# A change to a kernel

A Trainium2 kernel in raw Bass. Each change is traced through the code before it is run; then its result is given, and at the end why.

## The inputs

From the reference program:

~~~python
D_MODEL = 1024
BATCH = 1
SEQ = 1024
DEPTH = 1
DEC_BATCH = 8
DEC_SEQ = 8
PAST_LEN = 256
PAGE_SIZE = 128
ATT_WIDTH = D_MODEL // 2
SSM_WIDTH = D_MODEL - ATT_WIDTH
HEAD_DIM = 64
V_DIM = 2 * HEAD_DIM
N_HEADS = ATT_WIDTH // V_DIM
SSM_GROUP = 16
N_SSM_GROUPS = SSM_WIDTH // SSM_GROUP
SSM_STATE = 64
N_EXPERTS = 16
N_EXPERT_GROUPS = 4
EXPERTS_PER_GROUP = N_EXPERTS // N_EXPERT_GROUPS
TOP_K = 2
D_EXPERT = 512
Q_BLOCK = 128
DN_ALPHA = (2 * DEPTH) ** 0.25
DN_BETA = (8 * DEPTH) ** -0.25
LN_EPS = 1e-5
RMS_EPS = 1e-5
kernel_name = "hymba_s5_diffattn_moe_deepnorm_step"
~~~

The reference program's inputs, by name, type and shape:

~~~text
x_prompt: float32 [1, 1024, 1024]
x_sample: float32 [8, 8, 1024]
cache_k: float32 [1, 20, 128, 4, 128]
cache_v: float32 [1, 20, 128, 4, 128]
state_ssm_re: float32 [1, 8, 32, 64]
state_ssm_im: float32 [1, 8, 32, 64]
page_table: int32 [8, 2]
w_in: float32 [1, 1024, 2048]
w_out: float32 [1, 1024, 1024]
ln1_g: float32 [1, 1024]
ln1_b: float32 [1, 1024]
ln2_g: float32 [1, 1024]
ln2_b: float32 [1, 1024]
lambda_q1: float32 [1, 64]
lambda_k1: float32 [1, 64]
lambda_q2: float32 [1, 64]
lambda_k2: float32 [1, 64]
subln_g: float32 [1, 128]
ssm_lambda_re: float32 [1, 32, 64]
ssm_lambda_im: float32 [1, 32, 64]
ssm_log_dt: float32 [1, 32]
ssm_b_re: float32 [1, 32, 64, 16]
ssm_b_im: float32 [1, 32, 64, 16]
ssm_c_re: float32 [1, 32, 16, 64]
ssm_c_im: float32 [1, 32, 16, 64]
ssm_d: float32 [1, 512]
ssm_w_glu: float32 [1, 512, 512]
ssm_b_glu: float32 [1, 512]
router_w: float32 [1024, 16]
router_bias: float32 [16]
moe_w_gate: float32 [1, 16, 1024, 512]
moe_w_up: float32 [1, 16, 1024, 512]
moe_w_down: float32 [1, 16, 512, 1024]
~~~

## The kernel

This version passes the check below. Parts that the changes do not touch are left out, as marked.

~~~python
from contextlib import ExitStack
import numpy as np
import concourse.bass as bass
from concourse import mybir
F32 = mybir.dt.float32
I32 = mybir.dt.int32
F32R = mybir.dt.float32r
U32 = mybir.dt.uint32
ALU = mybir.AluOpType
ACT = mybir.ActivationFunctionType
AX = mybir.AxisListType
P = 128
D = 1024
KD = D // P
SEQ = 1024
NB_DEC, T_DEC = 8, 8
NS = NB_DEC * T_DEC
N = SEQ + NS
QB = SEQ // P
NBLK = QB + 1
H = 4
DH = 64
W = 512
PAGE = 128
NPG = 2
PAST = NPG * PAGE
NPOOL = 20
L = 8
CH = SEQ // L
# ... lines 30 to 35 left out
NEG = -1.0e30
EPS = 1e-5
ALPHA = 2.0 ** 0.25
# ... lines 39 to 45 left out
def rows(b):
    return P if b < QB else NS
def semaphores(nc, stage):
    taken = []
    stage.callback(nc.all_engine_barrier, sem_only=True)
    stage.callback(lambda: nc.clear_and_free_semaphores(taken))
    def sem(name):
        taken.append(nc.alloc_semaphore(name))
        return taken[-1]
# ... lines 55 to 57 left out
        self.eng, self.sem, self.n = eng, sem, 0
# ... lines 59 to 62 left out
def project(nc, io, s):
# ... lines 64 to 72 left out
        return rows(kind[1]) if kind[0] in ("v", "kn") else P
# ... lines 74 to 77 left out
    with ExitStack() as c:
        sb = lambda n, sh, dt=F32: c.enter_context(nc.sbuf_tensor(n, sh, dt))
        sem = semaphores(nc, c)
# ... lines 81 to 84 left out
        bank = [c.enter_context(nc.psum_tensor(f"pa{i}", [P, 512], F32)) for i in range(8)]
        x_in = [sem(f"x_in{i}") for i in range(3)]
# ... lines 87 to 115 left out
        with nc.Block() as block:
            @block.sync
            def _(sp):
                sp.dma_start(s.ident[:, :], io["c_ident"]).then_inc(id_in, 16)
                for b in range(NBLK):
# ... lines 121 to 124 left out
                    sp.dma_start(xn[b % 3][0:rows(b), :], src).then_inc(x_in[b % 3], 16)
# ... lines 126 to 149 left out
            def _(pe):
                pe.wait_ge(id_in, 16)
                def turn(b):
                    pe.wait_ge(x_in[b % 3], 16 * (b // 3 + 1))
# ... lines 154 to 196 left out
            def _(dve):
                def keep_xt(b):
                    dve.wait_ge(xt_made, b + 1)
                    r = rows(b)
                    for half in range(2):
                        src = bank[4 + 2 * (b % 2) + half][:, :].rearrange("p (k t) -> p k t", k=4)[:, :, 0:r]
                        last = nc.vector.tensor_copy(xT[:, 4 * half:4 * half + 4, b * P:b * P + r], src)
                    last.then_inc(xt_kept, 1)
                keep_xt(0)
                for i in range(len(tiles)):
                    if i + 1 < NBLK:
                        keep_xt(i + 1)
                    if i % 2 == 0:
                        empty(dve, i, lambda o, a, m: nc.vector.tensor_scalar(o, a, m, None, ALU.mult)) \
                            .then_inc(v_kept, 1)
            @block.scalar
            def _(act):
                wv = io["w_in"][0].rearrange("(p k) n -> p k n", k=KD)
                act.dma_start(wi[0][:, :, :], wv[:, :, 3 * W:4 * W]).then_inc(w_in[0], 16)
                for i in range(1, len(tiles), 2):
                    empty(act, i, lambda o, a, m: nc.scalar.activation(o, a, ACT.Copy, scale=m)) \
                        .then_inc(a_kept, 1)
def attend(nc, io, s):
    steps = [(h, i) for h in range(H) for i in range(QB)]
    with ExitStack() as c:
        sb = lambda n, sh, dt=F32: c.enter_context(nc.sbuf_tensor(n, sh, dt))
        sem = semaphores(nc, c)
        bias = sb("bias", [P, H, SEQ])
        S = [[sb(f"S{k}{j}", [P, SEQ]) for j in range(2)] for k in range(2)]
        Ex = [[sb(f"Ex{k}{j}", [P, SEQ]) for j in range(2)] for k in range(2)]
# ... lines 227 to 238 left out
        psS = [c.enter_context(nc.psum_tensor(f"psS{k}", [P, SEQ], F32)) for k in range(2)]
        psT = c.enter_context(nc.psum_tensor("psT", [P, SEQ], F32))
        psO = [c.enter_context(nc.psum_tensor(f"psO{k}", [P, 512], F32)) for k in range(2)]
        bias_in = [sem(f"bias_in{h}") for h in range(H)]
        lm_in, lm_sum, lm_exp, tab_in, k_in = sem("lm_in"), sem("lm_sum"), sem("lm_exp"), sem("tab_in"), sem("kc_in")
        scored, biased, negated, exped, lam_seq = sem("scored"), sem("biased"), sem("negated"), sem("exped"), sem("lam_seq")
        mixed, turned, turned_kept, summed, out_kept, squared, r_seq = (sem(n) for n in (
            "mixed", "turned", "turned_kept", "summed", "out_kept", "squared", "r_seq"))
        with nc.Block() as block:
            @block.sync
            def _(sp):
                for h in range(H):
                    sp.dma_start(bias[:, h, :], io["c_bias"][:, h, :]).then_inc(bias_in[h], 16)
                    if h == 0:
                        for n, name in enumerate(("lambda_q1", "lambda_k1", "lambda_q2", "lambda_k2")):
                            sp.dma_start(lmv[:, n, :], io[name].to_broadcast([P, DH])).then_inc(lm_in, 16)
                sp.dma_start(s.ptab[:, :], io["page_table"].rearrange("(o b) n -> o (b n)", o=1)).then_inc(tab_in, 16)
                sp.wait_ge(tab_in, 16)
                load_pages(sp, io, s, "cache_k", s.kc, k_in)
                sp.wait_ge(k_in, 16 * NB_DEC * NPG)
            def scores(pe, n):
                h, i = steps[n]
                nk = (i + 1) * P
                for j in range(2):
                    if n >= 1:
                        pe.wait_ge(biased, 2 * (n - 1) + j + 1)
                    for a in range(0, nk, 512):
                        m = min(512, nk - a)
                        last = pe.matmul(psS[j][:, a:a + m], s.qT[DH * j:DH * j + DH, h, i * P:(i + 1) * P],
                                         s.kT[DH * j:DH * j + DH, h, a:a + m], start=True, stop=True)
                    last.then_inc(scored, 1)
# ... lines 270 to 277 left out
            def values(pe, n):
                h, i = steps[n]
                pe.wait_ge(turned_kept, n + 1)
                if n >= 2:
                    pe.wait_ge(out_kept, n - 1)
                for j in range(i + 1):
                    last = pe.matmul(psO[n % 2][:, 0:P], wT[n % 2][:, j * P:(j + 1) * P],
                                     s.v[:, j, h * P:(h + 1) * P], start=(j == 0), stop=(j == i))
                last.then_inc(summed, 1)
            @block.tensor
            def _(pe):
                scores(pe, 0)
                scores(pe, 1)
                for n in range(len(steps)):
                    if n + 2 < len(steps):
                        scores(pe, n + 2)
                    turn(pe, n)
                    if n >= 1:
                        values(pe, n - 1)
                values(pe, len(steps) - 1)
            @block.vector
            def _(dve):
# ... lines 300 to 311 left out
                def add_bias(n):
                    h, i = steps[n]
                    nk = (i + 1) * P
                    if i == 0:
                        dve.wait_ge(bias_in[h], 16)
                    for j in range(2):
                        dve.wait_ge(scored, 2 * n + j + 1)
                        if n >= 2:
                            dve.wait_ge(exped, 2 * (n - 2) + j + 1)
                        nc.vector.tensor_tensor_reduce(
                            S[n % 2][j][:, 0:nk], psS[j][:, 0:nk], bias[:, h, (QB - 1 - i) * P:], 1.0, NEG,
                            ALU.add, ALU.max, mx[:, n, j:j + 1]).then_inc(biased, 1)
                    dve.wait_ge(biased, 2 * n + 2)
                    nc.vector.tensor_scalar(nm[:, n, :], mx[:, n, :], -1.0, None, ALU.mult).then_inc(negated, 1)
                def mix(n):
                    h, i = steps[n]
                    nk = (i + 1) * P
                    dve.wait_ge(exped, 2 * n + 2)
# ... lines 330 to 336 left out
                    nc.vector.scalar_tensor_tensor(w[n % 2][:, 0:nk], Ex[n % 2][1][:, 0:nk], cf[:, n:n + 1],
                                                   Ex[n % 2][0][:, 0:nk], ALU.mult, ALU.add).then_inc(mixed, 1)
# ... lines 339 to 346 left out
                for n in range(len(steps)):
                    mix(n)
                    if n + 2 < len(steps):
                        add_bias(n + 2)
# ... lines 351 to 354 left out
            def square(act, n):
# ... lines 356 to 359 left out
                nc.scalar.activation(sq[:, :], s.o[:, i, h * P:(h + 1) * P], ACT.Square,
                                     accum_out=s.ss[:, i, h:h + 1]).then_inc(squared, 1)
            @block.scalar
            def _(act):
                act.wait_ge(lm_sum, 1)
                nc.scalar.activation(lme[:, :], lms[:, :], ACT.Exp).then_inc(lm_exp, 1)
                def exps(n):
                    h, i = steps[n]
                    nk = (i + 1) * P
                    act.wait_ge(negated, n + 1)
                    if n >= 2:
                        act.wait_ge(mixed, n - 1)
                    for j in range(2):
                        nc.scalar.activation(Ex[n % 2][j][:, 0:nk], S[n % 2][j][:, 0:nk], ACT.Exp,
                                             bias=nm[:, n, j:j + 1], accum_out=l[:, n, j:j + 1]).then_inc(exped, 1)
                def keep_turned(n):
# ... lines 376 to 379 left out
                    nc.scalar.activation(wT[n % 2][:, 0:(i + 1) * P], psT[:, 0:(i + 1) * P], ACT.Copy) \
# ... lines 381 to 393 left out
        page = sp.value_load(s.ptab[0:1, n:n + 1], min_val=0, max_val=NPOOL - 1)
        src = io[cache][0].rearrange("n p h d -> n p (h d)")[bass.ds(page, 1), :, :]
        sp.dma_start(dst[:, n, :], src.rearrange("o p c -> p (o c)")).then_inc(done, 16)
def sample(nc, io, s):
    KC = PAST + NS
    with ExitStack() as c:
        sb = lambda n, sh, dt=F32: c.enter_context(nc.sbuf_tensor(n, sh, dt))
        sem = semaphores(nc, c)
        kc = s.kc
        vc = sb("vc", [P, NB_DEC * NPG, W])
        kcT = sb("kcT", [P, NB_DEC * NPG * P])
        bs = sb("bs", [P, H, KC])
        two = sb("two", [P, NS])
        sel = sb("sel", [P, 2])
# ... lines 408 to 424 stand in the diff
        with nc.Block() as block:
            @block.sync
            def _(sp):
                sp.dma_start(two[:, :], io["c_two"]).then_inc(m["consts_in"], 16)
                sp.dma_start(sel[:, :], io["c_sel"]).then_inc(m["consts_in"], 16)
                sp.dma_start(bs[:, :, :], io["c_bias_s"]).then_inc(m["consts_in"], 16)
                load_pages(sp, io, s, "cache_v", vc, m["v_in"])
            @block.gpsimd
            def _(pool):
                nc.gpsimd.memset(qf[:, :, :], 0.0).then_inc(m["zeroed"], 1)
                nc.gpsimd.memset(qm[:, :, :, :], 0.0).then_inc(m["zeroed"], 1)
            @block.tensor
            def _(pe):
                def keys(h):
                    for g in range(4):
                        if h >= 1:
                            pe.wait_ge(m["k_kept"], 4 * (h - 1) + g + 1)
                        for j in range(4):
                            n = 4 * g + j
                            last = pe.transpose(psK[g][:, j * P:(j + 1) * P], kc[:, n, h * P:(h + 1) * P], s.ident[:, :])
                        last.then_inc(m["k_turned"], 1)
                def scores(h):
# ... lines 447 to 464 stand in the diff
                    else:
# ... lines 466 to 474 stand in the diff
                    else:
                        pe.wait_ge(m["o_kept"], h)
                    pe.matmul(psO[:, 0:NS], s.v[0:NS, QB, h * P:(h + 1) * P], PT[h % 2][0:NS, 2 * NS:3 * NS],
                              start=True, stop=False, skip_group_check=True)
                    for b in range(NB_DEC):
                        for j in range(NPG):
                            last = pe.matmul(psO[:, b * T_DEC:(b + 1) * T_DEC], vc[:, NPG * b + j, h * P:(h + 1) * P],
# ... lines 482 to 491 stand in the diff
                for h in range(H):
                    for j in range(2):
                        r = slice(DH * j, DH * j + DH)
                        nc.vector.tensor_copy(qf[r, h, NS * j:NS * j + NS], s.qT[r, h, SEQ:N]).then_inc(m["q_ready"], 1)
# ... lines 496 to 527 stand in the diff
                for h in range(H):
                    for j in range(2):
                        r = slice(DH * j, DH * j + DH)
                        for bh in range(2):
                            at = NS * j + T_DEC * 4 * bh
                            dst = bass_diag(qm, r, h, 4 * bh, at)
                            nc.scalar.activation(dst, s.qT[r, h, SEQ + 32 * bh:SEQ + 32 * bh + 32]
                                                 .rearrange("p (b t) -> p b t", t=T_DEC), ACT.Copy).then_inc(m["q_ready"], 1)
                def keep_keys(h):
                    for g in range(4):
                        act.wait_ge(m["k_turned"], 4 * h + g + 1)
                        if h >= 1:
# ... lines 540 to 554 stand in the diff
                        act.wait_ge(m["squared"], h)
                    nc.scalar.activation(sq, s.o[0:NS, QB, h * P:(h + 1) * P], ACT.Square,
                                         accum_out=s.ss[0:NS, QB, h:h + 1]).then_inc(m["squared"], 1)
def bass_diag(qm, r, h, b0, at):
    flat = qm[r, h, :, :].rearrange("p b c -> p (b c)")
    lo = b0 * P + at
    need = 4 * (P + T_DEC)
    if lo + need <= NB_DEC * P:
        return flat[:, lo:lo + need].rearrange("p (b c) -> p b c", c=P + T_DEC)[:, :, 0:T_DEC]
    hi = NB_DEC * P - need
    return flat[:, hi:].rearrange("p (b c) -> p b c", c=P + T_DEC)[:, :, lo - hi:lo - hi + T_DEC]
def head_norm(nc, io, s):
    with ExitStack() as c:
        sb = lambda n, sh, dt=F32: c.enter_context(nc.sbuf_tensor(n, sh, dt))
        sem = semaphores(nc, c)
        rs = sb("rs", [P, NBLK * H])
        gcol = sb("gcol", [P, 1])
        an = [sb(f"an{k}", [P, W]) for k in range(2)]
        ps = [c.enter_context(nc.psum_tensor(f"psA{k}", [P, 512], F32)) for k in range(2)]
        g_in, seq, rooted, scaled, turned, kept = (sem(n) for n in "hn_g hn_seq hn_root hn_scaled hn_turned hn_kept".split())
        with nc.Block() as block:
            @block.sync
            def _(sp):
                sp.dma_start(gcol[:, :], io["subln_g"].rearrange("o v -> v o")).then_inc(g_in, 16)
            @block.vector
            def _(dve):
                ch = Chain(dve, seq)
                ssv = s.ss[:, :, :].rearrange("p b h -> p (b h)")
                ch(nc.vector.memset(s.ss[NS:P, QB, :], 1.0))
                ch(nc.vector.tensor_scalar(rs[:, :], ssv, 1.0 / P, EPS, ALU.mult, ALU.add))
                dve.wait_ge(g_in, 16)
                ch(nc.vector.tensor_scalar(gcol[:, :], gcol[:, :], 1.0 - LAM_INIT, None, ALU.mult))
                dve.wait_ge(rooted, 1)
                ch(nc.vector.reciprocal(rs[:, :], rs[:, :]))
                for b in range(NBLK):
                    r = rows(b)
                    if b >= 2:
                        dve.wait_ge(turned, b - 1)
                    for h in range(H):
                        last = nc.vector.tensor_scalar(an[b % 2][0:r, h * P:(h + 1) * P], s.o[0:r, b, h * P:(h + 1) * P],
                                                       rs[0:r, b * H + h:b * H + h + 1], None, ALU.mult)
                    last.then_inc(scaled, 1)
            @block.tensor
            def _(pe):
                for b in range(NBLK):
                    r = rows(b)
                    pe.wait_ge(scaled, b + 1)
                    if b >= 2:
                        pe.wait_ge(kept, b - 1)
                    for h in range(H):
                        last = pe.transpose(ps[b % 2][:, h * P:h * P + r], an[b % 2][0:r, h * P:(h + 1) * P],
                                            s.ident[0:r, 0:r])
                    last.then_inc(turned, 1)
            @block.scalar
            def _(act):
                act.wait_ge(seq, 3)
                nc.scalar.activation(rs[:, :], rs[:, :], ACT.Sqrt).then_inc(rooted, 1)
                for b in range(NBLK):
                    r = rows(b)
                    act.wait_ge(turned, b + 1)
                    nc.scalar.activation(s.aT[:, :, b * P:b * P + r],
                                         ps[b % 2][:, :].rearrange("p (h t) -> p h t", h=H)[:, :, 0:r],
                                         ACT.Copy, scale=gcol[:, 0:1]).then_inc(kept, 1)
# ... lines 618 to 625 left out
def ssm_tables(nc, io, s):
    with ExitStack() as c:
        sb = lambda n, sh, dt=F32: c.enter_context(nc.sbuf_tensor(n, sh, dt))
        sem = semaphores(nc, c)
# ... lines 630 to 648 left out
        bk = [c.enter_context(nc.psum_tensor(f"pt{k}", [P, 512], F32)) for k in range(8)]
# ... lines 650 to 654 left out
        with nc.Block() as block:
            @block.sync
            def _(sp):
                sp.dma_start(par[:, :, :], io["l_par"]).then_inc(p_in, 16)
                for t in range(T_DEC):
                    sp.dma_start(s.us8[:, :, t, :], s.us[t:NS:T_DEC, :].rearrange("b (g c) -> b g c", g=G)) \
                        .then_inc(us_in, 16)
                sp.dma_start(bre[:, :, :], io["l_bre"]).then_inc(e_in, 16)
                sp.dma_start(bim[:, :, :], io["l_bim"]).then_inc(e_in, 16)
                sp.dma_start(cre[:, :, :], io["l_cre"]).then_inc(c_in, 16)
                sp.dma_start(cim[:, :, :], io["l_cim"]).then_inc(c_in, 16)
                sp.dma_start(cbr[:, :, :], io["l_cbr"]).then_inc(cb_in, 16)
                sp.dma_start(cbi[:, :, :], io["l_cbi"]).then_inc(cb_in, 16)
                sp.dma_start(kd[:, :], io["l_d"]).then_inc(kd_in, 16)
            @block.scalar
            def _(act):
                act.wait_ge(p_in, 16)
                nc.scalar.activation(dt_[:, :], par[:, 2, :], ACT.Exp).then_inc(dts, 1)
                act.wait_ge(angles, 1)
                nc.scalar.activation(mg[:, 0, :], ld[:, :], ACT.Exp).then_inc(exps, 1)
                nc.scalar.activation(mg[:, 1, :], ld[:, :], ACT.Exp, scale=float(L)).then_inc(exps, 1)
# ... lines 676 to 679 left out
                for g in range(0, G, 4):
                    act.wait_ge(u_made, g // 4 + 1)
                    nc.scalar.activation(s.U[:, g:g + 4, 0:CH], bk[(g // 4) % 4][:, :].rearrange("p (g n) -> p g n", g=4),
                                         ACT.Copy).then_inc(u_kept, 1)
                act.wait_ge(u_made, G // 4 + 1)
                nc.scalar.activation(s.U[:, :, CH + 1:], bk[4][:, 0:G * NB_DEC].rearrange("p (g n) -> p g n", g=G),
                                     ACT.Copy).then_inc(u_kept, 1)
                for q in range(0, PR, 2):
# ... lines 688 to 690 left out
                    nc.scalar.activation(s.VTi[:, q:q + 2, :], src[:, :, 1, :], ACT.Copy).then_inc(v_kept, 1)
                act.wait_ge(t_zeroed, 1)
                for t in range(L):
                    n = (t + 1) * GC
                    act.wait_ge(t_made, t + 1)
                    nc.scalar.activation(s.T[0:n, :, t * GC:n], bk[t % 4][0:n, :].rearrange("p (g c) -> p g c", g=G),
                                         ACT.Copy).then_inc(t_kept, 1)
# ... lines 698 to 720 left out
            def _(dve):
# ... lines 722 to 791 left out
                nc.vector.tensor_tensor(kcol[:, :], bk[5][:, :], kd[:, :], ALU.add).then_inc(k_kept, 1)
            @block.tensor
            def _(pe):
# ... lines 795 to 825 left out
                for t in range(L):
# ... lines 827 to 829 left out
                    pe.matmul(bk[t % 4][0:n, :], s.ident[:, P - n:P], kcol[:, :], start=True, stop=True).then_inc(t_made, 1)
def ssm_scan(nc, io, s):
    with ExitStack() as c:
        sb = lambda n, sh, dt=F32: c.enter_context(nc.sbuf_tensor(n, sh, dt))
        sem = semaphores(nc, c)
# ... lines 835 to 846 left out
        bk = [c.enter_context(nc.psum_tensor(f"pv{k}", [P, 512], F32)) for k in range(8)]
# ... lines 848 to 861 left out
        with nc.Block() as block:
            @block.sync
            def _(sp):
                sp.dma_start(h0[:, 0, :, :], io["l_h0r"]).then_inc(h_in, 16)
                sp.dma_start(h0[:, 1, :, :], io["l_h0i"]).then_inc(h_in, 16)
                sp.wait_ge(ya_kept, YB)
                for t in range(T_DEC):
                    sp.dma_start(s.us[t:NS:T_DEC, :].rearrange("b (g c) -> b g c", g=G), s.us8[:, :, t, :]) \
                        .then_inc(us_back, 16)
                sp.wait_ge(fin_ready, 1)
                sp.dma_start(io["h_prompt"], fin[:, :, :]).then_inc(sent, 16)
                sp.wait_ge(hn_ready, 1)
                sp.dma_start(io["h_sample"], hn[:, :, :, :]).then_inc(sent, 16)
                sp.wait_ge(sent, 32)
            @block.tensor
            def _(pe):
# ... lines 878 to 888 left out
                for j in range(2 * YB):
# ... lines 890 to 895 left out
                    for gg in range(4):
# ... lines 897 to 899 left out
                        cols = slice(CH + 1, CH + 1 + NB_DEC) if sampled else slice(0, CH)
# ... lines 901 to 977 left out
            def _(act):
                for q in range(PR):
                    act.wait_ge(v_made, q + 1)
                    nc.scalar.activation(Vr[:, q, :], bk[4 + q % 4][:, 0:NC], ACT.Copy)
                    nc.scalar.activation(Vi[:, q, :], bk[4 + q % 4][:, 256:256 + NC], ACT.Copy).then_inc(v_kept, 1)
                for j in range(YB):
                    act.wait_ge(y_made, j + 1)
                    nc.scalar.activation(y_place(j), y_bank(j), ACT.Copy).then_inc(ya_kept, 1)
                act.wait_ge(yv_kept, YB)
                act.wait_ge(hn_ready, 1)
                for n in range(L + 3):
# ... lines 989 to 996 left out
                    if 1 <= n <= L + 1:
# ... lines 998 to 1001 left out
                        nc.scalar.activation(tw[o % 4][0:m, :], tz[o % 4][0:m, :], ACT.Tanh,
                                             scale=0.7978845608028654).then_inc(tanhed, 1)
                    if n >= 2:
# ... lines 1005 to 1008 left out
                        nc.scalar.activation(dst, src, ACT.Copy, scale=0.25).then_inc(g_kept, 1)
# ... lines 1010 to 1020 left out
def mix(nc, io, s):
    spans = [(0, 512), (512, 512), (SEQ, NS)]
    glu = [(k, n) for k in range(W // P) for n in range(3)]
    with ExitStack() as c:
        sb = lambda n, sh, dt=F32: c.enter_context(nc.sbuf_tensor(n, sh, dt))
        sem = semaphores(nc, c)
# ... lines 1027 to 1036 left out
        st, mv = sb("mst", [P, 2, 6]), sb("mmv", [P, 4])
        bk = [c.enter_context(nc.psum_tensor(f"pm{k}", [P, 512], F32)) for k in range(8)]
        (wg_in, wo_in, wr_in, b_in, l_in, seq, z_made, z_used, tanhed, s_made, m_made, m_used, normed, var_ready,
         rooted, turned, t_kept, l_made, l_kept, b_halved, first_in, lgt_zeroed) = (sem("mi_" + n) for n in (
            "wg wo wr b l seq z_made z_used tanhed s_made m_made m_used normed var_ready rooted turned t_kept "
            "l_made l_kept b_halved first_in lgt_zeroed").split())
        x_in = [sem(f"mi_x{k}") for k in range(2)]
        x_out = [sem(f"mi_xo{k}") for k in range(2)]
        with nc.Block() as block:
# ... lines 1046 to 1117 left out
            def _(pool):
                pool.wait_ge(b_in, 16)
                nc.gpsimd.tensor_scalar(bh[:, :], bh[:, :], 0.5, None, ALU.mult).then_inc(b_halved, 1)
            @block.vector
            def _(dve):
# ... lines 1123 to 1128 left out
                nc.vector.memset(s.lgt[:, QB, :], 0.0).then_inc(lgt_zeroed, 1)
                dve.wait_ge(l_in, 32)
                roots = [0]
                for b in range(NBLK):
                    r = rows(b)
                    dve.wait_ge(m_made, b + 1)
                    dve.wait_ge(x_in[b % 2], 16 * (b // 2 + 1))
# ... lines 1136 to 1138 left out
                    for half in range(2):
                        cols = slice(512 * half, 512 * half + 512)
# ... lines 1141 to 1144 left out
                    def root(ap, b=b):
                        dve.sem_inc(var_ready, 1)
                        dve.wait_ge(rooted, b + 1)
                    x = rr[b % 2][0:r, :]
                    layer_norm(ch, nc, x, x, lg, lb, st, mv, root).then_inc(normed, 1)
            @block.scalar
            def _(act):
# ... lines 1152 to 1159 left out
                for b in range(NBLK):
                    r = rows(b)
                    act.wait_ge(var_ready, b + 1)
                    nc.scalar.activation(mv[0:r, 2:3], mv[0:r, 2:3], ACT.Sqrt).then_inc(rooted, 1)
# ... lines 1164 to 1173 left out
                    nc.scalar.activation(s.lgt[0:r, b, :], bk[6 + b % 2][0:r, 0:E], ACT.Copy).then_inc(l_kept, 1)
def route(nc, io, s):
    with ExitStack() as c:
        sb = lambda n, sh, dt=F32: c.enter_context(nc.sbuf_tensor(n, sh, dt))
        sem = semaphores(nc, c)
        rb = sb("rb", [P, E])
        before = sb("before", [P, P])
# ... lines 1181 to 1202 left out
        (c_in, seq, tanhed, ones_set, m_ready, counted, slots_ready, placed) = (
            sem("ro_" + n) for n in "c_in seq tanhed ones m_ready counted slots placed".split())
        with nc.Block() as block:
            @block.sync
            def _(sp):
                sp.dma_start(rb[:, :], io["router_bias"].rearrange("(o e) -> o e", o=1).to_broadcast([P, E])).then_inc(c_in, 16)
                sp.dma_start(before[:, :], io["c_before"]).then_inc(c_in, 16)
                sp.dma_start(tok[:, :], io["c_tok"]).then_inc(c_in, 16)
                sp.dma_start(count[:, :], io["c_count"]).then_inc(c_in, 16)
                sp.dma_start(lower[:, :, :], io["c_lower"]).then_inc(c_in, 16)
            @block.scalar
            def _(act):
                nc.scalar.activation(sc[:, :, :], s.lgt[:, :, :], ACT.Tanh, scale=0.5).then_inc(tanhed, 1)
            @block.gpsimd
            def _(pool):
                nc.gpsimd.memset(ones[:, :], 1.0).then_inc(ones_set, 1)
            @block.tensor
            def _(pe):
                pe.wait_ge(c_in, 80)
                pe.wait_ge(ones_set, 1)
                pe.wait_ge(m_ready, 1)
                flat_m = M[:, :, :].rearrange("p b e -> p (b e)")
                pe.matmul(cnt[:, 0:NBLK * E], before[:, :], flat_m, start=True, stop=True)
                last = pe.matmul(cnt[:, NBLK * E:2 * NBLK * E], ones[:, :], flat_m, start=True, stop=True)
                last.then_inc(counted, 1)
                pe.wait_ge(slots_ready, 1)
                for i in range(2 * NBLK):
                    last = pe.matmul(held[:, :], same[:, i, :], holds[:, i, :], start=(i == 0), stop=(i == 2 * NBLK - 1))
                last.then_inc(placed, 1)
# ... lines 1232 to 1353 left out
def experts(nc, io, s):
    with ExitStack() as c:
        sb = lambda n, sh, dt=F32: c.enter_context(nc.sbuf_tensor(n, sh, dt))
        sem = semaphores(nc, c)
# ... lines 1358 to 1391 left out
        with nc.Block() as block:
            @block.sync
            def _(sp):
                for i in range(3):
                    sp.sem_inc(w_in[i], 16)
                with sp.Fori(1, E) as r:
                    e = sp.value_load(s.order[0:1, bass.ds(r, 1)], min_val=0, max_val=E - 1)
                    free = sp.value_load(s.split_by[0:1, bass.ds(r, 1)], min_val=1, max_val=E + 1)
                    for i in range(2):
                        sp.wait_ge(w_in[i], 16 * r)
                        sp.wait_ge(lo_made[i], free)
                        sp.dma_start(s.raw[:, slice(*PIECES[i])], expert_weights(io, e, i)).then_inc(w_in[i], 16)
# ... lines 1404 to 1406 left out
                with sp.Fori(1, NSB // 2) as bb:
                    with sp.If(bb > more):
                        for half in range(2):
                            cols = slice(half * D // 2, (half + 1) * D // 2)
                            dst = s.yd[bass.ds(bb * (2 * SLOTB), 2 * SLOTB), cols].rearrange("(j p) d -> p j d", p=P)
                            sp.dma_start(dst, nul[:, :].unsqueeze(1).to_broadcast([P, 2, D // 2])).then_inc(nul_sent, 16)
# ... lines 1413 to 1494 left out
            def _(act):
                def high(b, i, after=None):
# ... lines 1497 to 1500 left out
                    nc.scalar.activation(whi[:, at], s.raw[:, at], ACT.Copy).then_inc(hi_made[i], 1)
                def keep_x(b, j, old):
# ... lines 1503 to 1505 left out
                    nc.scalar.activation(xs[j][0][:, :], psX[:, :], ACT.Copy).then_inc(x_kept, 1)
                def keep_h(b, j, first):
# ... lines 1508 to 1510 left out
                    nc.scalar.activation(hs[j][0][:, :], psH[:, :], ACT.Copy).then_inc(h_kept, 1)
                def keep_y(b, j, bb):
# ... lines 1513 to 1515 left out
                    nc.scalar.activation(yb[j][:, :], psY[:, :], ACT.Copy).then_inc(y_kept, 1)
                    act.wait_ge(y_kept, b + 1)
                    act.dma_start(s.yd[bass.ds(b * P, P), :], yb[j][:, :]).then_inc(y_sent[j], 16)
                def load_down(r):
                    e = act.value_load(s.order[0:1, bass.ds(r, 1)], min_val=0, max_val=E - 1)
                    act.dma_start(s.raw[:, slice(*PIECES[2])], expert_weights(io, e, 2)).then_inc(w_in[2], 16)
# ... lines 1522 to 1527 left out
                def pair(bb, first):
                    for j in range(2):
# ... lines 1530 to 1536 left out
                        nc.scalar.activation(th[j][:, :], psG[:, :], ACT.Tanh, scale=0.5).then_inc(tanhed, 1)
# ... lines 1538 to 1561 left out
            def _(dve):
                def low(b, i):
                    at = slice(*PIECES[i])
# ... lines 1565 to 1595 left out
                        dve.wait_ge(h_kept, b + 1)
                        nc.vector.tensor_tensor(hs[j][1][:, :], psH[:, :], hs[j][0][:, :].bitcast(F32), ALU.subtract) \
                            .then_inc(h_split, 1)
                        if not (first and j == 0):
                            new = entry(dve, 2, b, 0, 1)
                            with dve.If(new > 0):
                                low(b, 2)
                over_pairs(dve, pair)
def combine(nc, io, s):
    with ExitStack() as c:
        sb = lambda n, sh, dt=F32: c.enter_context(nc.sbuf_tensor(n, sh, dt))
        sem = semaphores(nc, c)
        lg, lb = sb("cg", [P, D]), sb("cb", [P, D])
        ya = [[sb(f"ya{k}{j}", [P, D]) for j in range(4)] for k in range(2)]
# ... lines 1610 to 1618 stand in the diff
        with nc.Block() as block:
            @block.gpsimd
            def _(pool):
                def gather(b):
                    r = rows(b)
                    if b >= 4:
                        pool.wait_ge(taken, b - 3)
                    for k in range(2):
                        nc.gpsimd.indirect_dma_start(
                            ya[k][b % 4][0:r, :], None, s.yd,
                            bass.IndirectOffsetOnAxis(ap=s.slots[0:r, k, b:b + 1], axis=0)).then_inc(y_in[b % 4], 16)
                for b in range(4):
                    gather(b)
                pool.wait_ge(l_in, 32)
                for b in range(NBLK):
                    o = out[b % 3][0:rows(b), :]
                    pool.wait_ge(weighted, b + 1)
                    nc.gpsimd.tensor_tensor(o, o, lb[0:rows(b), :], ALU.add).then_inc(biased, 1)
# ... lines 1637 to 1639 left out
            def _(sp):
                sp.dma_start(lg[:, :], io["ln2_g"].to_broadcast([P, D])).then_inc(l_in, 16)
                sp.dma_start(lb[:, :], io["ln2_b"].to_broadcast([P, D])).then_inc(l_in, 16)
                def load(b):
                    r = rows(b)
                    sp.dma_start(x1[b % 4][0:r, :], s.x1d[b * P:b * P + r, :]).then_inc(x_in[b % 4], 16)
                for b in range(4):
                    load(b)
                for b in range(NBLK):
                    r = rows(b)
                    if b + 4 < NBLK:
                        sp.wait_ge(taken, b + 1)
                        load(b + 4)
                    sp.wait_ge(biased, b + 1)
                    dst = io["y_prompt"][0, b * P:(b + 1) * P, :] if b < QB else io["y_sample"].rearrange("b t d -> (b t) d")
# ... lines 1655 to 1699 stand in the diff
                    ch(nc.vector.bn_aggr(m[:, 0:2], st[0:r, :, :].rearrange("p a b -> p (a b)")))
                    nc.vector.tensor_scalar(m[:, 2:3], m[:, 1:2], EPS, None, ALU.add).then_inc(var_ready, 1)
                    if b >= 1:
                        weigh(b - 1)
                    dve.wait_ge(rooted, b + 1)
                    ch(nc.vector.reciprocal(m[:, 3:4], m[:, 2:3]))
                    nc.vector.tensor_scalar(m[:, 4:5], m[:, 0:1], m[:, 3:4], -1.0, ALU.mult, ALU.mult) \
                        .then_inc(stats_ready, 1)
                weigh(NBLK - 1)
def constants():
    ident = np.eye(P, dtype=np.float32)
    slope = 2.0 ** (-8.0 * np.arange(1, H + 1, dtype=np.float32) / H)
    dist = np.arange(P)[:, None] - (np.arange(SEQ)[None, :] - (SEQ - P))
    bias = np.where(dist[:, None, :] >= 0, -slope[None, :, None] * dist[:, None, :], NEG)
    r = np.arange(P)
    seq, t = (r % NS) // T_DEC, r % T_DEC
    past = PAST + t[:, None] - np.arange(PAST)[None, :]
    new = t[:, None] - (np.arange(NS) % T_DEC)[None, :]
    same = seq[:, None] == (np.arange(NS) // T_DEC)[None, :]
    dist_s = np.concatenate([past, np.where(same, new, -1)], 1)
    bias_s = np.where(dist_s[:, None, :] >= 0, -slope[None, :, None] * dist_s[:, None, :], NEG)
    two = np.concatenate([np.eye(NS), np.eye(NS)], 0)
    sel = np.stack([r < NS, r >= NS], 1).astype(np.float32)
    f = lambda a: np.ascontiguousarray(a, dtype=np.float32)
    before = (r[:, None] < r[None, :])
    tok = np.arange(NBLK)[None, :] * P + r[:, None]
    return {"c_before": f(before), "c_tok": f(tok), "c_count": f(np.tile(r, (P, 1))),
            "c_lower": f(np.tile(np.tri(EG, EG, -1), (P, 1, 1))), "c_ident": ident, "c_bias": f(bias), "c_bias_s": f(bias_s), "c_two": f(two), "c_sel": f(sel)}
# ... lines 1728 to 1746 left out
    for ch in range(GC):
# ... lines 1748 to 1751 left out
def program(nc, io):
    s = Stage()
    with ExitStack() as c:
        sb = lambda n, sh, dt=F32: c.enter_context(nc.sbuf_tensor(n, sh, dt))
        s.ident = sb("ident", [P, P])
        s.lgt = sb("lgt", [P, NBLK, E])
        s.slots = sb("slots", [P, 2, NBLK], I32)
        s.gates = sb("gates", [P, 2, NBLK])
# ... lines 1760 to 1781 left out
        sb = lambda n, sh, dt=F32: c.enter_context(nc.sbuf_tensor(n, sh, dt))
# ... lines 1783 to 1837 left out
~~~

## The check

Each version is built for the chip and then run in the instruction-level simulator with its race detector on. The run must end, and the outputs must be finite and agree with the reference within bounds. A version can fail by a data race, a semaphore race, a deadlock, NaN or inf, wrong values, a read of memory that it has not written, or a refusal by the build. The simulator fills memory that was never written with NaN and refuses most reads of bytes that still belong to an earlier tile.

## Change 1, to the kernel above

~~~diff
--- before.py
+++ after.py
@@ -408,17 +408,16 @@
         sg = sb("sg", [P, 1])
         qf = sb("qf", [P, H, P])
         qm = sb("qm", [P, H, NB_DEC, P])
-        S = sb("sS", [P, KC])
-        Ex = sb("sE", [P, KC])
+        Ex = [sb(f"sE{k}", [P, KC]) for k in range(2)]
         PT = [sb(f"sPT{k}", [P, 3 * NS]) for k in range(2)]
         oT = [sb(f"soT{k}", [P, NS]) for k in range(2)]
         st = sb("sst", [P, H, 4])
         sq = kcT[0:NS, 0:P]
         psK = [c.enter_context(nc.psum_tensor(f"psK{k}", [P, 512], F32)) for k in range(4)]
-        psS = c.enter_context(nc.psum_tensor("spS", [P, 512], F32))
+        psS = [c.enter_context(nc.psum_tensor(f"spS{k}", [P, 512], F32)) for k in range(2)]
         psP = c.enter_context(nc.psum_tensor("spP", [P, 512], F32))
         psO = c.enter_context(nc.psum_tensor("spO", [P, 512], F32))
-        psN = c.enter_context(nc.psum_tensor("spN", [P, 512], F32))
+        psN = [psS[(h + 1) % 2][0:NS, 0:P] for h in range(H)]
         names = ("consts_in v_in zeroed q_ready sg_ready k_turned k_kept scored biased negated exped "
                  "scaled recip pairs pairs_kept summed o_kept o_turned o_out squared").split()
         m = {n: sem("s_" + n) for n in names}
@@ -447,18 +446,16 @@
                     pe.wait_ge(m["k_kept"], 4 * (h + 1))
                     if h == 0:
                         pe.wait_ge(m["q_ready"], 2 * H + 4 * H)
-                    else:
-                        pe.wait_ge(m["biased"], h)
+                    if h >= 2:
+                        pe.wait_ge(m["biased"], h - 1)
+                    if h >= 3:
+                        pe.wait_ge(m["o_out"], h - 2)
                     for b in range(NB_DEC):
-                        pe.matmul(psS[:, 0:PAST], qm[:, h, b, :], kcT[:, b * PAST:(b + 1) * PAST],
+                        pe.matmul(psS[h % 2][:, 0:PAST], qm[:, h, b, :], kcT[:, b * PAST:(b + 1) * PAST],
                                   start=(b == 0), stop=(b == NB_DEC - 1))
-                    pe.matmul(psS[:, PAST:KC], qf[:, h, :], s.kT[:, h, SEQ:N], start=True, stop=True) \
+                    pe.matmul(psS[h % 2][:, PAST:KC], qf[:, h, :], s.kT[:, h, SEQ:N], start=True, stop=True) \
                         .then_inc(m["scored"], 1)
-                keys(0)
-                for h in range(H):
-                    scores(h)
-                    if h + 1 < H:
-                        keys(h + 1)
+                def pairs(h):
                     pe.wait_ge(m["scaled"], h + 1)
                     if h == 0:
                         pe.wait_ge(m["consts_in"], 48)
@@ -466,9 +463,10 @@
                         pe.wait_ge(m["pairs_kept"], h)
                     for j in range(3):
                         n = P if j < 2 else NS
-                        last = pe.matmul(psP[0:n, j * NS:(j + 1) * NS], Ex[:, j * P:j * P + n], two[:, :],
+                        last = pe.matmul(psP[0:n, j * NS:(j + 1) * NS], Ex[h % 2][:, j * P:j * P + n], two[:, :],
                                          start=True, stop=True)
                     last.then_inc(m["pairs"], 1)
+                def values(h):
                     pe.wait_ge(m["pairs_kept"], h + 1)
                     if h == 0:
                         pe.wait_ge(m["v_in"], 16 * NB_DEC * NPG)
@@ -482,10 +480,23 @@
                                              PT[h % 2][:, j * NS + b * T_DEC:j * NS + (b + 1) * T_DEC],
                                              start=False, stop=(b == NB_DEC - 1 and j == NPG - 1), skip_group_check=True)
                     last.then_inc(m["summed"], 1)
+                def turn_o(h):
                     pe.wait_ge(m["o_kept"], h + 1)
+                    pe.wait_ge(m["biased"], min(h + 2, H))
+                    pe.transpose(psN[h], oT[h % 2][:, :], s.ident[:, :]).then_inc(m["o_turned"], 1)
+                keys(0)
+                scores(0)
+                keys(1)
+                for h in range(H):
+                    if h + 1 < H:
+                        scores(h + 1)
+                    if h + 2 < H:
+                        keys(h + 2)
+                    pairs(h)
                     if h >= 1:
-                        pe.wait_ge(m["o_out"], h)
-                    pe.transpose(psN[0:NS, 0:P], oT[h % 2][:, :], s.ident[:, :]).then_inc(m["o_turned"], 1)
+                        turn_o(h - 1)
+                    values(h)
+                turn_o(H - 1)
             @block.vector
             def _(dve):
                 dve.wait_ge(m["zeroed"], 2)
@@ -496,32 +507,48 @@
                 dve.wait_ge(m["consts_in"], 48)
                 nc.vector.scalar_tensor_tensor(sg[:, :], sel[:, 1:2], s.nlam[:, 0:1], sel[:, 0:1],
                                                ALU.mult, ALU.add).then_inc(m["sg_ready"], 1)
-                for h in range(H):
+                def add_bias(h):
                     dve.wait_ge(m["scored"], h + 1)
-                    if h >= 1:
-                        dve.wait_ge(m["exped"], h)
-                    nc.vector.tensor_tensor_reduce(S[:, :], psS[:, 0:KC], bs[:, h, :], 1.0, NEG, ALU.add,
+                    if h >= 2:
+                        dve.wait_ge(m["pairs"], h - 1)
+                    nc.vector.tensor_tensor_reduce(Ex[h % 2][:, :], psS[h % 2][:, 0:KC], bs[:, h, :], 1.0, NEG, ALU.add,
                                                    ALU.max, st[:, h, 0:1]).then_inc(m["biased"], 1)
                     dve.wait_ge(m["biased"], h + 1)
                     nc.vector.tensor_scalar(st[:, h, 1:2], st[:, h, 0:1], -1.0, None, ALU.mult).then_inc(m["negated"], 1)
+                def scale(h):
                     dve.wait_ge(m["exped"], h + 1)
                     nc.vector.reciprocal(st[:, h, 3:4], st[:, h, 2:3]).then_inc(m["recip"], 1)
                     dve.wait_ge(m["recip"], h + 1)
                     dve.wait_ge(m["sg_ready"], 1)
-                    nc.vector.tensor_scalar(Ex[:, :], Ex[:, :], st[:, h, 3:4], sg[:, 0:1], ALU.mult,
+                    nc.vector.tensor_scalar(Ex[h % 2][:, :], Ex[h % 2][:, :], st[:, h, 3:4], sg[:, 0:1], ALU.mult,
                                             ALU.mult).then_inc(m["scaled"], 1)
+                def keep_pairs(h):
                     dve.wait_ge(m["pairs"], h + 1)
                     if h >= 2:
                         dve.wait_ge(m["summed"], h - 1)
                     nc.vector.tensor_copy(PT[h % 2][:, 0:2 * NS], psP[:, 0:2 * NS])
                     nc.vector.tensor_copy(PT[h % 2][0:NS, 2 * NS:3 * NS], psP[0:NS, 2 * NS:3 * NS]) \
                         .then_inc(m["pairs_kept"], 1)
+                def keep_o(h):
                     dve.wait_ge(m["summed"], h + 1)
                     if h >= 2:
                         dve.wait_ge(m["o_turned"], h - 1)
                     nc.vector.tensor_copy(oT[h % 2][:, :], psO[:, 0:NS]).then_inc(m["o_kept"], 1)
+                def put_o(h):
                     dve.wait_ge(m["o_turned"], h + 1)
-                    nc.vector.tensor_copy(s.o[0:NS, QB, h * P:(h + 1) * P], psN[0:NS, 0:P]).then_inc(m["o_out"], 1)
+                    nc.vector.tensor_copy(s.o[0:NS, QB, h * P:(h + 1) * P], psN[h]).then_inc(m["o_out"], 1)
+                add_bias(0)
+                scale(0)
+                for h in range(H):
+                    if h + 1 < H:
+                        add_bias(h + 1)
+                    keep_pairs(h)
+                    if h + 1 < H:
+                        scale(h + 1)
+                    if h >= 1:
+                        put_o(h - 1)
+                    keep_o(h)
+                put_o(H - 1)
             @block.scalar
             def _(act):
                 act.wait_ge(m["zeroed"], 2)
@@ -540,15 +567,17 @@
                             act.wait_ge(m["scored"], h)
                         nc.scalar.activation(kcT[:, g * 512:(g + 1) * 512], psK[g][:, :], ACT.Copy) \
                             .then_inc(m["k_kept"], 1)
+                def exp(h):
+                    act.wait_ge(m["negated"], h + 1)
+                    nc.scalar.activation(Ex[h % 2][:, :], Ex[h % 2][:, :], ACT.Exp, bias=st[:, h, 1:2],
+                                         accum_out=st[:, h, 2:3]).then_inc(m["exped"], 1)
                 keep_keys(0)
-                for h in range(H):
+                exp(0)
+                keep_keys(1)
+                for h in range(1, H):
+                    exp(h)
                     if h + 1 < H:
                         keep_keys(h + 1)
-                    act.wait_ge(m["negated"], h + 1)
-                    if h >= 1:
-                        act.wait_ge(m["pairs"], h)
-                    nc.scalar.activation(Ex[:, :], S[:, :], ACT.Exp, bias=st[:, h, 1:2],
-                                         accum_out=st[:, h, 2:3]).then_inc(m["exped"], 1)
                 for h in range(H):
                     act.wait_ge(m["o_out"], h + 1)
                     if h >= 1:
@@ -1610,9 +1639,12 @@
         x1 = [sb(f"x1{j}", [P, D]) for j in range(4)]
         t = [sb(f"ct{j}", [P, D]) for j in range(3)]
         out = [sb(f"co{j}", [P, D]) for j in range(3)]
+        diag = sb("cdiag", [P, NBLK, 2, P])
+        alpha = sb("calpha", [P, P])
+        bk = [c.enter_context(nc.psum_tensor(f"pc{k}", [P, D], F32)) for k in range(3)]
         st, mv = sb("cst", [P, 2, 6]), sb("cmv", [P, NBLK, 5])
-        l_in, seq, scaled, taken, var_ready, rooted, stats_ready, normalised, weighted, biased = (
-            sem("co_" + n) for n in "l_in seq scaled taken var rooted stats normalised weighted biased".split())
+        l_in, seq, diag_set, taken, var_ready, rooted, stats_ready, normalised, weighted, biased = (
+            sem("co_" + n) for n in "l_in seq diag taken var rooted stats normalised weighted biased".split())
         y_in = [sem(f"co_y{j}") for j in range(4)]
         x_in = [sem(f"co_x{j}") for j in range(4)]
         o_out = [sem(f"co_o{j}") for j in range(3)]
@@ -1655,45 +1687,54 @@
                     sp.dma_start(dst, out[b % 3][0:r, :]).then_inc(o_out[b % 3], 16)
                 for j in range(3):
                     sp.wait_ge(o_out[j], 16 * (NBLK // 3))
+            @block.tensor
+            def _(pe):
+                pe.wait_ge(diag_set, 1)
+                for b in range(NBLK):
+                    r = rows(b)
+                    pe.wait_ge(y_in[b % 4], 32 * (b // 4 + 1))
+                    pe.wait_ge(x_in[b % 4], 16 * (b // 4 + 1))
+                    if b >= 3:
+                        pe.wait_ge(normalised, b - 2)
+                    for half in range(2):
+                        cols = slice(half * 512, half * 512 + 512)
+                        out = bk[b % 3][0:r, cols]
+                        pe.matmul(out, alpha[0:r, 0:r], x1[b % 4][0:r, cols], start=True, stop=False)
+                        pe.matmul(out, diag[0:r, b, 0, 0:r], ya[0][b % 4][0:r, cols], start=False, stop=False)
+                        last = pe.matmul(out, diag[0:r, b, 1, 0:r], ya[1][b % 4][0:r, cols], start=False, stop=True)
+                    last.then_inc(taken, 1)
             @block.scalar
             def _(act):
-                def scale(b):
-                    a0 = ya[0][b % 4][0:rows(b), :]
-                    act.wait_ge(y_in[b % 4], 32 * (b // 4 + 1))
-                    nc.scalar.activation(a0, a0, ACT.Copy, scale=s.gates[0:rows(b), 0, b:b + 1]).then_inc(scaled, 1)
-                scale(0)
                 for b in range(NBLK):
                     r = rows(b)
-                    if b + 1 < NBLK:
-                        scale(b + 1)
                     act.wait_ge(var_ready, b + 1)
                     nc.scalar.activation(mv[0:r, b, 2:3], mv[0:r, b, 2:3], ACT.Sqrt).then_inc(rooted, 1)
                     act.wait_ge(stats_ready, b + 1)
-                    x = t[b % 3][0:r, :]
-                    nc.scalar.activation(x, x, ACT.Identity, scale=mv[0:r, b, 3:4], bias=mv[0:r, b, 4:5]) \
+                    if b >= 3:
+                        act.wait_ge(weighted, b - 2)
+                    nc.scalar.activation(t[b % 3][0:r, :], bk[b % 3][0:r, :], ACT.Identity, scale=mv[0:r, b, 3:4], bias=mv[0:r, b, 4:5]) \
                         .then_inc(normalised, 1)
             @block.vector
             def _(dve):
                 ch = Chain(dve, seq)
-                dve.wait_ge(l_in, 32)
                 def weigh(b):
                     r = rows(b)
                     dve.wait_ge(normalised, b + 1)
+                    if b == 0:
+                        dve.wait_ge(l_in, 32)
                     if b >= 3:
                         dve.wait_ge(o_out[b % 3], 16 * (b // 3))
                     nc.vector.tensor_tensor(out[b % 3][0:r, :], t[b % 3][0:r, :], lg[0:r, :], ALU.mult) \
                         .then_inc(weighted, 1)
+                nc.vector.tensor_scalar(alpha[:, :], s.ident[:, :], ALPHA, None, ALU.mult)
+                for b in range(NBLK):
+                    for k in range(2):
+                        last = nc.vector.tensor_scalar(diag[:, b, k, :], s.ident[:, :], s.gates[:, k, b:b + 1], None,
+                                                       ALU.mult)
+                last.then_inc(diag_set, 1)
                 for b in range(NBLK):
                     r = rows(b)
-                    a0, a1, x = ya[0][b % 4][0:r, :], ya[1][b % 4][0:r, :], x1[b % 4][0:r, :]
-                    tb, m = t[b % 3][0:r, :], mv[0:r, b, :]
-                    dve.wait_ge(scaled, b + 1)
-                    dve.wait_ge(y_in[b % 4], 32 * (b // 4 + 1))
-                    if b >= 3:
-                        dve.wait_ge(weighted, b - 2)
-                    ch(nc.vector.scalar_tensor_tensor(tb, a1, s.gates[0:r, 1, b:b + 1], a0, ALU.mult, ALU.add))
-                    dve.wait_ge(x_in[b % 4], 16 * (b // 4 + 1))
-                    nc.vector.scalar_tensor_tensor(tb, x, ALPHA, tb, ALU.mult, ALU.add).then_inc(taken, 1)
+                    tb, m = bk[b % 3][0:r, :], mv[0:r, b, :]
                     dve.wait_ge(taken, b + 1)
                     nc.vector.bn_stats(st[0:r, 0, :], tb[:, 0:512])
                     ch(nc.vector.bn_stats(st[0:r, 1, :], tb[:, 512:D]))
~~~

### Trace

1. The diff, hunk by hunk.
- `sample` allocation: `S` goes, `Ex` becomes two `[P, KC]` buffers, `psS` two banks, and `psN[h]` is a view of `psS[(h + 1) % 2][0:NS, 0:P]`.
- `sample` PE: the loop splits into `pairs`, `values`, `turn_o` in a new order; `scores` gets waits on `biased` and `o_out`.
- `sample` DVE: split into `add_bias`, `scale`, `keep_pairs`, `keep_o`, `put_o`.
- `sample` ACT: `exp` works in place on `Ex[h % 2]`; order with `keep_keys` changes.
- `combine` allocation: `diag`, `alpha`, three `[P, D]` PSUM tensors `bk`; `scaled` becomes `diag_set`.
- `combine` engines: PE forms the weighted sum and increments `taken`; ACT loses `scale` and normalises from PSUM to `t`; DVE builds diagonals, and the `l_in` wait moves into `weigh`.

2. Space. `sample` PSUM: 4 + 2 + 1 + 1 = 8 banks, as before (4+1+1+1+1). Its SBUF is level: S plus Ex was two rows of 320 floats, now two Ex. `combine` PSUM: 3 × 4 KiB = 6 banks. `combine` SBUF grows by 9·2·128·4 = 9216 plus 512 bytes. Its printed large buffers come to 80 KiB plus that; the persistent total is in left-out lines, so no full sum can be formed.

3. Does `psS` get overwritten while still wanted? `scores(0)` fills bank 0, `scores(1)` bank 1. `scores(2)` waits `biased` ≥ 1, so `add_bias(0)` has read bank 0. `scores(3)` waits `biased` ≥ 2 for `add_bias(1)`, and `o_out` ≥ 1 for `put_o(0)`, whose `psN[0]` lies in bank 1. Every reuse by scores has its reader waited for.

4. And the transposes into the same banks? `turn_o(0)` writes bank 1 after `biased` ≥ 2. `turn_o(1)` writes bank 0 after `biased` ≥ 3, which is `add_bias(2)`. `turn_o(2)` writes bank 1 after `biased` ≥ 4, which is `add_bias(3)`. `turn_o(3)` uses `min(5, 4)` = 4, bank 0. Its predecessor there is `psN[1]`, read by `put_o(1)`; is that ordered? `turn_o(3)` waits `o_kept` ≥ 4, from `keep_o(3)`. On DVE, a strict FIFO, `put_o(1)` runs in trip 2 and `keep_o(3)` in trip 3; moreover ACT/DVE data passing aside, `keep_o(3)` follows the DVE waits of `put_o(2)`. For `psN[0]` against `turn_o(2)`, `scores(3)` already waited `o_out` ≥ 1. No PE write meets a DVE read in one bank.

5. PSUM bits. A start clears bits over its whole bank on the written quadrants, as the Trainium skill's PSUM page says, so an open group in a shared bank would suffer. In `scores` the eight accumulating matmuls end with `stop` before the `PAST:KC` start. `turn_o` comes between complete groups: bank 1 gets `turn_o(0)` in PE trip 1 and `scores(3)` in trip 2. No open sum is cut.

6. Is `Ex` safe in place? `add_bias(h)` writes `Ex[h % 2]`; `exp(h)` waits `negated` ≥ h+1, which DVE issues after waiting `biased` ≥ h+1; `scale(h)` waits `exped` ≥ h+1; `pairs(h)` waits `scaled` ≥ h+1. Reuse: `add_bias(2)` waits `pairs` ≥ 1, `add_bias(3)` waits `pairs` ≥ 2. Those cover the removed ACT wait on `pairs`.

7. Deadlock in `sample`? PE: keys 0, scores 0, keys 1; scores 1 needs `k_kept` 8. ACT runs `keep_keys(0)`, then `exp(0)`, which needs `negated` 1 from `add_bias(0)`, which needs `scored` 1: available. Then `keep_keys(1)` gives 8. DVE's `scale(0)` has `exped` 1, `add_bias(1)` gets `scored` 2. Trip 0: `pairs(0)`, `keep_pairs(0)`, `values(0)`; `scale(1)` gets `exped` 2, then `keep_o(0)`. Trip 1: `scores(2)` needs `k_kept` 12, made by ACT after `exp(1)`, and `keys(2)` was issued in trip 0. `turn_o(0)` has `o_kept` 1 and `biased` 2. DVE trip 1 runs `put_o(0)` before `keep_o(1)`, while PE runs `turn_o(0)` before `values(1)`: the orders agree. Trip 2: `scores(3)` needs `o_out` 1, made in DVE trip 1. Trip 3: `pairs(3)` has `scaled` 4 from trip 2; `values(3)` needs `o_kept` 3, then `turn_o(3)` and `put_o(3)`. The chain runs out.

8. Remaining `sample` buffers. `keep_pairs(2)` waits `summed` 1 before `PT[0]`; `pairs(h)` waits `pairs_kept` h before `psP`; `values(h)` waits `o_kept` h before `psO`; `keep_o(2)` waits `o_turned` 1 before `oT[0]`. `sq` overlays `kcT`: ACT reaches it after `exp(3)`, whose `negated` 4 follows `scored` 4, hence the last read of `kcT`.

9. `combine` algebra. A matmul gives `lhsT.T @ rhs`; `diag[p, q]` is ident times `gates[p]`, so row q receives gate[q]·ya[q], and `alpha` gives ALPHA·x1. For b = 8, r = 64 on every operand, so the upper rows of `ya` and `x1` stay out of the contraction. Each half is 512 fp32 in one bank, with flags start, middle, stop. Local `out` in the PE function shadows the list there only.

10. Are all `gates` written? The new read takes `s.gates[:, k, b:b + 1]` over 128 partitions, including 64 to 127 for b = 8, where earlier code took `0:r`. The writer in `route` is left out. Printed lines show `s.lgt[:, QB, :]` zeroed over all partitions and `sc[:, :, :]` and `flat_m` used full width, consistent with a full write but not proof of it.

11. `combine` ordering. PE waits `y_in` 32·(b//4+1) and `x_in` 16·(b//4+1); for b = 8 that is 96 and 48. `taken` rides on the last of six matmuls, and matmuls complete in program order, so pool's `taken` b−3 and sync's `taken` b+1 protect both `ya` slots and `x1`. `bk[b % 3]` reuse: PE waits `normalised` b−2, the ACT read of b−3; that read follows `stats_ready`, hence DVE's `bn_stats`. `t[b % 3]`: ACT waits `weighted` b−2, the `weigh(b - 3)` read. ACT and DVE read one `bk` only in sequence; different b % 3 means different banks.

12. Cycles in `combine`? At b = 3 PE needs `normalised` 1; ACT 0 needs `stats_ready` 1, which DVE gives without PE 3. DVE 1 weighs 0 after `normalised` 1. ACT 3 needs `weighted` 1, already made in DVE trip 1. The pool line issuing gathers past 3 is left out; its wait on `taken` has the same meaning as before. `weigh(0)` takes `l_in` 32 before the first `lg` read.

13. Operands. `bn_stats` has one PSUM input of 512; ACT reads two banks as `attend` does with `psT`; `tensor_tensor_reduce` has one PSUM and one SBUF input. DVE builds `alpha` before `diag_set` on its FIFO.

14. Weighing. No fault is found in the printed lines. The riskiest new access is `psN` inside the score banks, closed by `pe.wait_ge(m["biased"], min(h + 2, H))` and `pe.wait_ge(m["o_out"], h - 2)`. The remaining doubt is the full-width `gates` read and hidden space. The version is expected to pass.

Verdict before the run: it passes the check (chance of passing: 86 in 100).

### Result

The version passed the check.

## Why change 1 passed

A near version failed with a data race:

~~~text
PsumBankConflict: PSUM bank conflict (core 0): DVE READ(spP) and the earlier PE WRITE(spP) both use PSUM bank 6, partitions 0-31, and nothing orders them: the earlier instruction is PE instruction #943 and engine DVE is only synchronized with PE instructions through #942.
Prior Instruction I-2965 :  PE Matmult wait:S[s_o_kept]>=1 out=[dt.float32@spP_set+256:[[512, 64], [1, 128]]] in=[dt.float32@ident_set:[[128, 128], [1, 128]], dt.float32@soT0_set:[[64, 128], [1, 64]]] start_tensor_calc=True stop_tensor_calc=True is_transpose=True tile_size=(128, 64) tile_position=(0, 0)  update:S[s_o_turned]++1
[cut]
~~~

From that version to this one:

~~~diff
--- before.py
+++ after.py
@@ -418,5 +418,5 @@
         psP = c.enter_context(nc.psum_tensor("spP", [P, 512], F32))
         psO = c.enter_context(nc.psum_tensor("spO", [P, 512], F32))
-        psN = psP[0:NS, 256:256 + P]
+        psN = [psS[(h + 1) % 2][0:NS, 0:P] for h in range(H)]
         names = ("consts_in v_in zeroed q_ready sg_ready k_turned k_kept scored biased negated exped "
                  "scaled recip pairs pairs_kept summed o_kept o_turned o_out squared").split()
@@ -449,4 +449,6 @@
                     if h >= 2:
                         pe.wait_ge(m["biased"], h - 1)
+                    if h >= 3:
+                        pe.wait_ge(m["o_out"], h - 2)
                     for b in range(NB_DEC):
                         pe.matmul(psS[h % 2][:, 0:PAST], qm[:, h, b, :], kcT[:, b * PAST:(b + 1) * PAST],
@@ -481,7 +483,6 @@
                 def turn_o(h):
                     pe.wait_ge(m["o_kept"], h + 1)
-                    if h >= 1:
-                        pe.wait_ge(m["o_out"], h)
-                    pe.transpose(psN, oT[h % 2][:, :], s.ident[:, :]).then_inc(m["o_turned"], 1)
+                    pe.wait_ge(m["biased"], min(h + 2, H))
+                    pe.transpose(psN[h], oT[h % 2][:, :], s.ident[:, :]).then_inc(m["o_turned"], 1)
                 keys(0)
                 scores(0)
@@ -536,5 +537,5 @@
                 def put_o(h):
                     dve.wait_ge(m["o_turned"], h + 1)
-                    nc.vector.tensor_copy(s.o[0:NS, QB, h * P:(h + 1) * P], psN).then_inc(m["o_out"], 1)
+                    nc.vector.tensor_copy(s.o[0:NS, QB, h * P:(h + 1) * P], psN[h]).then_inc(m["o_out"], 1)
                 add_bias(0)
                 scale(0)
~~~

The fragile place is where `turn_o` puts its transposed output. Near version: `psN = psP[0:NS, 256:256 + P]`. The PE order is `pairs(1)`, `turn_o(0)`, `values(1)`. `keep_pairs(1)` waits only for `pairs` ≥ 2, so the DVE can be reading columns 0 to 191 of `psP` while the transpose, waiting on `s_o_kept` ≥ 1, writes columns 256 to 383. The message names that transpose as #943 and the DVE as synchronized through #942. The read is likely `keep_pairs(1)`, since `put_o(0)` waits `o_turned`.

The rule is in the message and the PSUM page: ordering goes by bank and quadrant, so disjoint columns do not help.

In this version `psN[h]` lies in `psS[(h + 1) % 2]`. The DVE's score read there is `add_bias(h + 1)`, which `pe.wait_ge(m["biased"], min(h + 2, H))` puts before the transpose: 2, 3, 4, then 4 for h = 3, where no later score exists. Refilling that bank is covered by `pe.wait_ge(m["o_out"], h - 2)`: `scores(3)` waits for `put_o(0)`. `psP` now holds only pair results, refilled after `pairs_kept`.

The trace in hindsight. The forecast was right. Step 4 decided it: `biased` targets 2, 3, 4 and 4 precede the transposes, and step 3 closed `scores(3)` with `o_out` ≥ 1. Step 10 rested on the left-out writer of `s.gates`, and step 2 on a space total that could not be formed; the pass settles both for the simulator and the build. Step 12 relied on an unprinted line that issues the gathers past 3 (the wait on `taken` inside `gather` is printed), settled likewise. Nothing here was run on a chip. The trace named no fault.

To carry over. When a PSUM result is moved into a bank that another engine still reads under a reordered schedule, check a wait against every such read of that bank, even when the columns are disjoint, and a wait before the bank is refilled.
